# A change to a kernel

A Trainium2 kernel in raw Bass. Each change is traced through the code before it is run; then its result is given, and at the end why.

## The inputs

From the reference program:

~~~python
D_MODEL = 1024
BATCH = 1
SEQ = 512
DEPTH = 1
ATTN_GROUPS = ((128, 1), (512, 4), (2048, 16))
N_ATTN_GROUPS = len(ATTN_GROUPS)
ATTN_HEADS_PER_GROUP = 4
ATTN_HEAD_DIM = 128
ATTN_WIDTH = N_ATTN_GROUPS * ATTN_HEADS_PER_GROUP * ATTN_HEAD_DIM
ATTN_OUT_WIDTH = ATTN_HEADS_PER_GROUP * ATTN_HEAD_DIM
ROPE_THETA = 500000.0
ROPE_DIM = ATTN_HEAD_DIM // 4
MLSTM_HEADS = 4
MLSTM_WIDTH = D_MODEL
MLSTM_HEAD_DIM = MLSTM_WIDTH // MLSTM_HEADS
MLSTM_CHUNK = 64
CONV_WIDTH = 4
N_EXPERTS = 32
TOP_K = 4
D_FF = D_MODEL
SWIGLU_LIMIT = 7.0
SWIGLU_ALPHA = 1.702
MOE_BLOCK = 128
RMS_EPS = 1e-5
LN_EPS = 1e-5
IN_SPLIT_SIZES = (ATTN_WIDTH, ATTN_WIDTH, ATTN_WIDTH,
                  MLSTM_WIDTH, MLSTM_WIDTH, MLSTM_WIDTH,
                  MLSTM_WIDTH,
                  MLSTM_HEADS, MLSTM_HEADS,
                  D_MODEL, D_MODEL)
D_IN = sum(IN_SPLIT_SIZES)
kernel_name = 'hybrid_dilated_attn_mlstm_moe_block'
_drawn_inputs = setup_inputs
def setup_inputs(seed: int = 0) -> dict:
    key = jax.random.key(seed)
    ks = jax.random.split(key, 20)
    f32 = jnp.float32
    nrm = lambda k, shp: jax.random.normal(k, shp, f32)
    H = MLSTM_HEADS
    b_i = 0.1 * nrm(ks[5], (DEPTH, H))
    b_f = jnp.linspace(3.0, 6.0, H, dtype=f32)[None, :] + 0.1 * nrm(ks[6], (DEPTH, H))
    return {
        'x': nrm(ks[0], (BATCH, SEQ, D_MODEL)),
        'positions': (jnp.arange(SEQ, dtype=jnp.int32)[None, :]
                      + jax.random.randint(ks[1], (BATCH, 1), 0, 4096, dtype=jnp.int32)),
        'g_mix': 1.0 + 0.05 * nrm(ks[2], (DEPTH, D_MODEL)),
        'w_in': nrm(ks[3], (DEPTH, D_MODEL, D_IN)) * D_MODEL ** -0.5,
        'conv_qk': nrm(ks[4], (DEPTH, CONV_WIDTH, 2 * MLSTM_WIDTH)) * CONV_WIDTH ** -0.5,
        'b_if': jnp.concatenate([b_i, b_f], axis=-1),
        'g_mlstm_norm': 1.0 + 0.05 * nrm(ks[7], (DEPTH, MLSTM_WIDTH)),
        'w_attn_out': nrm(ks[8], (DEPTH, ATTN_OUT_WIDTH, D_MODEL)) * ATTN_OUT_WIDTH ** -0.5,
        'w_mlstm_out': nrm(ks[9], (DEPTH, MLSTM_WIDTH, D_MODEL)) * MLSTM_WIDTH ** -0.5,
        'w_mix_out': nrm(ks[10], (DEPTH, D_MODEL, D_MODEL)) * D_MODEL ** -0.5,
        'g_ffn': 1.0 + 0.05 * nrm(ks[11], (DEPTH, D_MODEL)),
        'w_router': nrm(ks[12], (DEPTH, D_MODEL, N_EXPERTS)) * D_MODEL ** -0.5,
        'b_router': 0.01 * nrm(ks[13], (DEPTH, N_EXPERTS)),
        'w_gate_up': nrm(ks[14], (DEPTH, N_EXPERTS, D_MODEL, 2 * D_FF)) * D_MODEL ** -0.5,
        'b_gate_up': 0.02 * nrm(ks[15], (DEPTH, N_EXPERTS, 2 * D_FF)),
        'w_down': nrm(ks[16], (DEPTH, N_EXPERTS, D_FF, D_MODEL)) * D_FF ** -0.5,
        'b_down': 0.02 * nrm(ks[17], (DEPTH, N_EXPERTS, D_MODEL)),
        'g_final': 1.0 + 0.05 * nrm(ks[18], (D_MODEL,)),
    }
def setup_inputs(seed=0):
    import zlib
    import numpy as np
    out = dict(_drawn_inputs(seed))
    spreads = {}
    factors = {'b_gate_up': 5.289, 'b_down': 6.091}
    for name, (base, spread) in spreads.items():
        noise = np.random.default_rng([zlib.crc32(name.encode()), seed]).standard_normal(out[name].shape)
        drawn = base * np.exp(spread * noise) if base else spread * noise
        out[name] = __import__('jax').numpy.asarray(drawn.astype(out[name].dtype))
    for name, factor in factors.items():
        out[name] = (out[name] * factor).astype(out[name].dtype)
    return out
~~~

## The kernel

This version passes the check below. Parts that the changes do not touch are left out, as marked.

~~~python
from contextlib import ExitStack
import numpy as np
import concourse.bass as bass
from concourse import mybir
F32 = mybir.dt.float32
F32R = mybir.dt.float32r
BF16 = mybir.dt.bfloat16
I32 = mybir.dt.int32
U32 = mybir.dt.uint32
ALU = mybir.AluOpType
ACT = mybir.ActivationFunctionType
AX = mybir.AxisListType
P = 128
# ... lines 14 to 24 left out
STOP = 9
# ... lines 26 to 45 left out
        self.nc, self.at, self.end = nc, start, end
    def tensor(self, name, shape, dt=F32):
        size = 1
        for n in shape[1:]:
            size *= n
        size = -(-size * (2 if dt == BF16 else 4) // 32) * 32
        assert self.at + size <= self.end, f"{name}: {self.at + size} of {self.end}"
        t = self.nc.alloc_sbuf_tensor_at(name, shape, dt, offset=self.at)
        self.at += size
        return t
def hybrid_block(nc, x, positions, g_mix, w_in, conv_qk, b_if, g_mlstm_norm, w_attn_out, w_mlstm_out, w_mix_out,
                 g_ffn, w_router, b_router, w_gate_up, b_gate_up, w_down, b_down, g_final, out):
    _, T, D = x.shape
    NT = T // P
    KD = D // P
# ... lines 61 to 63 left out
    H = 4
    G = 3
# ... lines 66 to 78 left out
    GA = MF + H
    GM = GA + D
# ... lines 81 to 93 left out
    late_split = Region(nc, keep.at, keep.at + 4 * D * 4)
    hres = keep.tensor("hres", [P, NT, D])
    router_xT = Region(nc, keep.at, keep.at + KD * T * 4)
    xh = keep.tensor("xh", [P, KD, T], F32R)
    router = Region(nc, keep.at, keep.at + KD * T * 4)
# ... lines 99 to 101 left out
    ident = keep.tensor("ident", [P, P])
# ... lines 103 to 114 left out
    chunk_a = Region(nc, router_xT.at - KD * T * 4, router_xT.at)
    chunk_b = Region(nc, router_xT.at, router_xT.at + 2 * D * 4)
    GMIX, GFFN, GMEM = TAPS * CT, TAPS * CT + KD, TAPS * CT + 2 * KD
    RING = 12 * F2 * 4
    mixed = Region(nc, keep.at, keep.at + RING)
    attT = mixed.tensor("attT", [P, H, T])
    memT = mixed.tensor("memT", [P, KD, T])
    mem = Region(nc, mixed.at, mixed.end)
# ... lines 123 to 125 left out
    mvraw = mem.tensor("mvraw", [P, 2, T])
# ... lines 127 to 131 left out
    sgo = mem.tensor("sgo", [P, 2, T])
# ... lines 133 to 145 left out
    pre = Region(nc, mixed.at, mixed.end)
# ... lines 147 to 153 left out
    norm = Region(nc, mixed.at, mixed.end)
# ... lines 155 to 157 left out
    att = Region(nc, mixed.at, mixed.end)
    qk = att.tensor("qk", [P, 2 * G, T])
    avraw = att.tensor("avraw", [P, G, T])
    vh = att.tensor("vh", [P, G, NT, P])
    SC = T + 2 * P
    sm = att.tensor("sm", [P, 2, SC])
    pr = att.tensor("pr", [P, 2, SC])
    pT = att.tensor("pT", [P, 6, P])
    rs = att.tensor("rs", [ROT, 2 * G, T])
    smax = att.tensor("smax", [P, 2, 4])
    brow = att.tensor("brow", [P, F2 + D])
    mrg = Region(nc, mixed.at, mixed.end)
    attR = mrg.tensor("attR", [P, H, T], F32R)
# ... lines 171 to 179 stand in the diff
    mergedT = tail.tensor("mergedT", [P, KD, T])
    wraw = tail.tensor("wraw", [P, 4, D])
    split0 = tail.tensor("split0", [P, 2, 2, D], F32R)
    split1 = late_split.tensor("split1", [P, 2, 2, D], F32R)
    fcol = tail.tensor("fcol", [P, 2])
    masks = Region(nc, keep.at + RING, tail.end)
# ... lines 186 to 188 left out
    start = Region(nc, pre.at, mixed.end)
# ... lines 190 to 196 left out
    exp_ring = Region(nc, keep.at, keep.at + RING)
    rests = Region(nc, exp_ring.at, exp_ring.end)
# ... lines 199 to 201 left out
    ex = Region(nc, keep.at + RING, nc.sbuf_usable_end)
# ... lines 203 to 243 left out
    with ctx:
        ps = ctx.enter_context(nc.psum_tensor("ps", [P, 8, BANK], F32))
# ... lines 246 to 260 left out
        m4_made, sines_done, num_out = sem("m4_made"), sem("sines_done"), sem("num_out")
        gate_mm, gate_abs, gate_ln, gate_rows, gate_T, gate_cols, nmb_mm, nmb_ready = (
            sem(n) for n in ("gate_mm", "gate_abs", "gate_ln", "gate_rows", "gate_T", "gate_cols", "nmb_mm", "nmb_ready"))
        w_used, proj_out = sem("w_used"), sem("proj_out")
        conv_ready, qk_ready, cols_ready, wexp_ready, mv_T, vN_ready, at_mm, at_ready, num_mm, hvar_ready, hstd_ready, hn_ready, hn_T, mem_ready = (
            sem(n) for n in ("conv_ready", "qk_ready", "cols_ready", "wexp_ready", "mv_T", "vN_ready", "at_mm", "at_ready",
                             "num_mm", "hvar_ready", "hstd_ready", "hn_ready", "hn_T", "mem_ready"))
        rot_ready, av_T, vh_ready, s_mm, smax_ready, exp_ready, pr_ready, pr_T, pT_act, pT_dve, pv_mm, att_ready = (
            sem(n) for n in ("rot_ready", "av_T", "vh_ready", "s_mm", "smax_ready", "exp_ready", "pr_ready", "pr_T", "pT_act",
                             "pT_dve", "pv_mm", "att_ready"))
        sg_ready, merged, mix_mm, h_ready = (sem(n) for n in ("sg_ready", "merged", "mix_mm", "h_ready"))
# ... lines 272 to 288 left out
        N_MEM, N_ATT, N_MRG = 8, 3 * G, 8
        ATT0 = N_MEM * H
        MRG0 = ATT0 + N_ATT * H
# ... lines 292 to 309 left out
        def _(sp):
# ... lines 311 to 324 left out
            for j, c in enumerate(mem_cols(0)):
# ... lines 326 to 330 left out
            with sp.Fori(1, H) as h:
                for j, c in enumerate([sp.snap(c) for c in mem_cols(h)]):
                    sp.wait_ge(w_split, N_MEM * h + j - 3)
                    load_tile(j % 4, c)
            for j, c in enumerate(att_cols(0)):
                sp.wait_ge(w_split, ATT0 + j - (3 if j < 3 else 2))
                load_tile(j % 3, c)
            sp.wait_ge(mem_ready, 2 * H)
# ... lines 339 to 341 left out
            with sp.Fori(1, H) as h:
                for j, c in enumerate([sp.snap(c) for c in att_cols(h)]):
                    sp.wait_ge(w_split, ATT0 + N_ATT * h + j - 2)
                    load_tile(j % 3, c)
            def merge_tiles(b, first=False):
                at = [P * (2 * b + u) + k0 for u in range(2) for k0 in (GA, GM, 0, 0)]
                if not first:
                    at = [sp.snap(a) for a in at]
                for u in range(2):
                    for j, w in enumerate((w_in_v, w_in_v, wa_v, wm_v)):
                        if j == 0:
                            sp.wait_ge(w_split, MRG0 + N_MRG * b + 4 * u - (2 if first and u == 0 else 3))
                        if j == 1:
                            sp.wait_ge(w_split, MRG0 + N_MRG * b + 4 * u)
                        load_tile(j, at[4 * u + j], w)
            merge_tiles(0, first=True)
# ... lines 358 to 360 left out
            with sp.Fori(1, KD // 2) as b:
                merge_tiles(b)
            sp.wait_ge(w_used, MIX0)
# ... lines 364 to 368 left out
            if STOP < 5:
                return
            sp.wait_ge(merged, KD)
            def load_gu(e, s):
                nc.sync.dma_start(guw[:, s, :], gu_v[:, bass.ds(e, 1), s, :].rearrange("p a n -> p (a n)")).then_inc(gu_in[s], DMA)
            def load_dn(e, s):
                nc.sync.dma_start(dnw[:, 2 * s:2 * s + 2, :],
                                  dn_v[:, bass.ds(e, 1), 2 * s:2 * s + 2, :].rearrange("p a k n -> p (a k) n")).then_inc(dn_in[s], DMA)
            def store_normed():
                for i in range(NT):
                    sp.wait_ge(hw_ready, i + 1)
                    nc.sync.dma_start(xn_v[:, i, :], xw2[:, i % 2, :]).then_inc(xn_stored[i], DMA)
            for s in range(3, KD):
                load_gu(0, s)
            for s in range(KD // 2 - 1):
                load_dn(0, s)
            sp.wait_ge(mix_mm, 2 * NT)
            for s in range(3):
                load_gu(0, s)
            load_dn(0, KD // 2 - 1)
            store_normed()
            for s in range(KD):
                sp.wait_ge(gu_used, s + 1)
                load_gu(1, s)
            with sp.Fori(2, E) as e:
                before = sp.snap(e - 1)
                for s in range(KD):
                    sp.wait_ge(gu_used, KD * (e - 1) + s + 1)
                    load_gu(e, s)
                for s in range(KD // 2):
                    sp.wait_ge(dn_used, (KD // 2) * (e - 2) + s + 1)
                    load_dn(before, s)
            for s in range(KD // 2):
                sp.wait_ge(dn_used, (KD // 2) * (E - 2) + s + 1)
                load_dn(E - 1, s)
            with sp.If(many(sp) > 0):
                with sp.Fori(1, NT) as b:
                    with sp.Fori(0, E) as e:
# ... lines 407 to 410 left out
                        for s in range(KD // 2):
                            sp.wait_ge(dn_used, (KD // 2) * (g_idx - 1) + s + 1)
                            load_dn(e, s)
# ... lines 414 to 423 left out
        def _(pool):
# ... lines 425 to 429 left out
            own.step(g.memset(ident[:], 0.0))
            table("ident", g.affine_select(out=ident[:], in_=ident[:], compare_op=ALU.not_equal, fill=1.0, base=0,
# ... lines 432 to 453 left out
            for j in range(N_MEM):
                rest(j, j % 4)
            pool.wait_ge(w_split, N_MEM)
# ... lines 457 to 467 left out
            with pool.Fori(1, H) as h:
# ... lines 469 to 472 left out
            pool.wait_ge(w_split, ATT0 + N_ATT)
# ... lines 474 to 508 left out
            def table_of(e, m):
                pool.wait_ge(meta_mm, m)
                g.tensor_copy(te[:], tbl[:, bass.ds(e, 1), :, :].rearrange("p a i v -> p (a i) v")).then_inc(te_ready, 1)
# ... lines 512 to 520 left out
            def scatter(e, gi):
# ... lines 522 to 525 left out
                g.indirect_dma_start(out=y_rows, out_offset=bass.IndirectOffsetOnAxis(ap=sidx[:, 0:1], axis=0),
# ... lines 527 to 538 left out
            with pool.Fori(2, E) as e:
# ... lines 540 to 544 left out
            with pool.If(many(pool) > 0):
                common, own = own, Chain(pool, pool_over)
                with pool.Fori(1, NT) as b:
                    with pool.Fori(0, E) as e:
# ... lines 549 to 558 left out
        def _(pe):
            mm, tr = nc.tensor.matmul, nc.tensor.transpose
            pe.wait_ge(tables, made["ident"])
            pe.wait_ge(vec_in, 4 * DMA)
            tr(ps[:, 7, 0:88], vrow[:, :], ident[0:88, 0:88]).then_inc(vecT_done, 1)
            pe.wait_ge(tables, made["rows"])
            tr(ps[:, 6, 0:1], frow[0:1, 0, :], ident[0:1, 0:1])
            tr(ps[:, 6, 1:2], frow[0:1, 1, :], ident[0:1, 0:1]).then_inc(vecT_done, 1)
            def transpose_rows(xw, ready, used, done, i):
                pe.wait_ge(ready, i + 1)
                for b in range(2):
                    if i >= 2:
                        pe.wait_ge(done, 2 * (i - 2) + b + 1)
                    for k in range(4):
                        last = tr(ps[:, 2 * (i % 2) + b, k * P:(k + 1) * P], xw[:, i % 2, (4 * b + k) * P:(4 * b + k + 1) * P], ident[:])
# ... lines 574 to 576 left out
            def product(out, wh, wl, rh, rl, nk):
                for k in range(nk):
                    mm(out, wh(k), rh[:, k, :], start=(k == 0), stop=False)
                    mm(out, wh(k), rl[:, k, :], start=False, stop=False)
                    last = mm(out, wl(k), rh[:, k, :], start=False, stop=(k == nk - 1))
# ... lines 582 to 585 left out
            def project(n, slot, bank, rh=xh, rl=xl, nk=KD):
                pe.wait_ge(w_split, n + 1)
                product(ps[:, bank, :], lambda k: split(slot)[:, 0, k * P:(k + 1) * P], lambda k: split(slot)[:, 1, k * P:(k + 1) * P],
                        rh, rl, nk).then_inc(w_used, 1)
            def mem_tile(h, j):
                n = N_MEM * h + j
                if not isinstance(h, int) or n >= 2:
                    pe.wait_ge(proj_out, n - 1)
                project(n, j % 4, j % 2)
            def mem_gates():
                pe.wait_ge(tables, made["ce"])
                pe.wait_ge(gate_rows, 2)
                for i in range(NT):
                    last = tr(ps[:, 5, i * 64:(i + 1) * 64], ce[:, i * P:(i + 1) * P], ident[0:64, 0:64])
                last.then_inc(gate_T, 1)
                for h in range(H):
# ... lines 602 to 608 stand in the diff
                    for u in range(2):
                        last = tr(ps[:, 2 + i // 2, (i % 2) * MDH + u * P:(i % 2) * MDH + (u + 1) * P],
                                  mvraw[:, u, i * P:(i + 1) * P], ident[:])
                    if i % 2:
                        last.then_inc(mv_T, 1)
                pe.wait_ge(qk_ready, h + 1)
                for j in range(NT):
                    pe.wait_ge(at_ready, NT * h + j - 1 if j > 0 else NT * h)
                    for c in range(2):
# ... lines 618 to 623 stand in the diff
                    if i >= 2:
                        pe.wait_ge(num_out, NT * h + i - 1)
# ... lines 626 to 631 stand in the diff
                        last = tr(ps[:, 2 + c, i * P:(i + 1) * P], hh[:, i, c * P:(c + 1) * P], ident[:])
                last.then_inc(hn_T, 1)
            for j in range(4):
                mem_tile(0, j)
            mem_gates()
            for j in range(4, N_MEM):
# ... lines 638 to 698 stand in the diff
                            pe.wait_ge(merged, 2 * b)
                            pe.wait_ge(am_split, 1 if j == 2 else 3)
                        project(MRG0 + N_MRG * b + 4 * u + j, j, 4 * u + j, rh, rl, nk)
# ... lines 702 to 709 stand in the diff
            for i in range(NT):
                for n in range(2):
                    if i >= 2:
                        pe.wait_ge(h_ready, 2 * (i - 2) + n + 1)
                    for k in range(KD):
                        if i == 0 and n == 0:
                            pe.wait_ge(wmix_in[k], DMA)
                        last = mm(ps[:, 4 + 2 * (i % 2) + n, :], mergedT[:, k, i * P:(i + 1) * P], (wmix0[:, k, n * BANK:(n + 1) * BANK] if k < KD - 2 else wmix1[:, k - KD + 2, n * BANK:(n + 1) * BANK]),
                                  start=(k == 0), stop=(k == KD - 1))
                    last.then_inc(mix_mm, 1)
            if STOP < 5:
# ... lines 721 to 724 left out
            for i in range(NT):
# ... lines 726 to 728 left out
                for k in range(KD):
                    last = mm(ps[:, 4, i * E:(i + 1) * E], xn2T[:, k, i * P:(i + 1) * P], wr[:, k, :], start=(k == 0), stop=(k == KD - 1))
# ... lines 731 to 733 left out
            for i in range(NT):
                for j in range(i):
                    mm(ps[:, 5, i * E:(i + 1) * E], onesb[:], memb[:, j, :], start=(j == 0), stop=False)
                mm(ps[:, 5, i * E:(i + 1) * E], tri[:], memb[:, i, :], start=(i == 0), stop=True)
            for j in range(NT):
                last = mm(ps[:, 5, NT * E:(NT + 1) * E], onesb[:], memb[:, j, :], start=(j == 0), stop=(j == NT - 1))
            last.then_inc(pos_mm, 1)
            GUB, DNB, TB0, TB1 = 0, 4, 7, 6
            def slots_of(m):
                pe.wait_ge(sel_ready, NT * (m + 1))
                for i in range(NT):
                    last = mm(ps[:, TB1, 0:4], sels[:, i, :], te[:, i, :], start=(i == 0), stop=(i == NT - 1))
                last.then_inc(meta_mm, 1)
            def rows_T(m, xi):
                pe.wait_ge(gathered, DMA * (xi + 1))
                for b, bank in enumerate((TB0, TB1)):
                    if b == 1:
                        pe.wait_ge(meta_ready, 2 * (m + 1))
                    for k in range(4):
                        last = tr(ps[:, bank, k * P:(k + 1) * P], xg[:, (4 * b + k) * P:(4 * b + k + 1) * P], ident[:])
                    last.then_inc(xg_T, 1)
            def gate_up(e, xi, gi):
                pe.wait_ge(xT_ready, 2 * (xi + 1))
                pe.wait_ge(up_read, gi)
                for n in range(4):
                    mm(ps[:, GUB + n, :], sel[:, bass.ds(e, 1), :].rearrange("p a s -> p (a s)"), bsp[:, n * BANK:(n + 1) * BANK],
                       start=True, stop=False)
                for k in range(KD):
                    pe.wait_ge(gu_split, KD * gi + k + 1)
                    for n in range(4):
                        cols = slice(n * BANK, (n + 1) * BANK)
                        mm(ps[:, GUB + n, :], xTh[:, k, :], guh[k % 4][:, cols], start=False, stop=False)
                        mm(ps[:, GUB + n, :], xTh[:, k, :], gul[:, k, cols], start=False, stop=False)
                    for n in range(4):
                        last = mm(ps[:, GUB + n, :], xTl[:, k, :], guh[k % 4][:, n * BANK:(n + 1) * BANK], start=False, stop=(k == KD - 1))
                    last.then_inc(gu_used, 1)
            def down(e, gi):
                pe.wait_ge(actT_ready, 2 * (gi + 1))
                pe.wait_ge(y_ready, 2 * gi)
                for n in range(2):
                    mm(ps[:, DNB + n, :], sel[:, bass.ds(e, 1), :].rearrange("p a s -> p (a s)"),
                       bsp[:, F2 + n * BANK:F2 + (n + 1) * BANK], start=True, stop=False)
                for k in range(KD):
                    if k % 2 == 0:
                        pe.wait_ge(dn_in[k // 2], DMA * (gi + 1))
                    for n in range(2):
                        last = mm(ps[:, DNB + n, :], actT[:, k, :], dnw[:, k, n * BANK:(n + 1) * BANK], start=False, stop=(k == KD - 1))
                    if k % 2:
                        last.then_inc(dn_used, 1)
            def act_rows_T(gi, xi):
                pe.wait_ge(act_ready, gi + 1)
                pe.wait_ge(xT_ready, 2 * (xi + 1))
                for b, bank in enumerate((TB0, TB1)):
# ... lines 787 to 807 left out
            with pe.Fori(2, E) as e:
                expert_turn(e)
            down(E - 1, E - 1)
            with pe.If(many(pe) > 0):
                with pe.Fori(1, NT) as b:
                    with pe.Fori(0, E) as e:
# ... lines 814 to 820 left out
        def _(sc):
# ... lines 822 to 835 left out
            nc.scalar.copy(wifh[:], wif[:]).then_inc(wif_round, 1)
            for n in range(2 * NT):
                sc.wait_ge(xt_ready, n + 1)
                nc.scalar.copy(xh[:, 4 * (n % 2):4 * (n % 2) + 4, (n // 2) * P:(n // 2 + 1) * P],
                               xt[:, n % 2, :].rearrange("p (k c) -> p k c", k=4)).then_inc(xh_ready, 1)
            def round_tile(slot, uses):
                sc.wait_ge(w_in_slot[slot], DMA * uses)
                nc.scalar.copy(split(slot)[:, 0, :], wraw[:, slot, :]).then_inc(rounded, 1)
            def next_of_mem(h, j):
                j = j + 3
                if j < N_MEM:
                    round_tile(j % 4, 2 * h + j // 4 + 1)
                else:
                    round_tile(j - N_MEM, 2 * h + 3)
            def next_of_att(h, j):
                j = j + 3
                if j < N_ATT:
                    round_tile(j % 3, 2 * H + 3 * h + j // 3 + 1)
                else:
                    round_tile(j - N_ATT, 2 * H + 3 * h + 4)
            def next_of_merge(b, t, last):
                t = t + 3
                if t >= N_MRG and last:
                    return
                if t >= N_MRG:
                    b, t = b + 1, t - N_MRG
                s = t % 4
                round_tile(s, (2 * H if s == 3 else 5 * H) + 2 * b + t // 4 + 1)
            round_tile(0, 1)
            round_tile(1, 1)
            sc.wait_ge(xw_ready, NT)
            round_tile(2, 1)
            sc.wait_ge(angle_ready, 2)
            a(rcos[:], ang[:, 1, :], ACT.Sin).then_inc(sines_ready, 1)
            a(rsin[:], ang[:, 2, :], ACT.Sin).then_inc(sines_ready, 1)
# ... lines 871 to 882 stand in the diff
                    sc.wait_ge(sines_done, 1)
# ... lines 884 to 902 stand in the diff
                    a(wexp[:, j, j * P:(j + 1) * P], nmd[:, j * P:(j + 1) * P], ACT.Exp, bias=ch[:, j:j + 1]).then_inc(wexp_ready, 1)
                    if j < NT - 1:
                        a(wexp[:, j, (j + 1) * P:T], nmb[:, bass.ds(h, 1), (j + 1) * P:T].rearrange("p a t -> p (a t)"),
                          ACT.Exp, bias=ch[:, j:j + 1]).then_inc(wexp_ready, 1)
                for b in range(2):
# ... lines 908 to 961 stand in the diff
            if STOP < 5:
                return
            for i in range(NT):
                if i:
                    sc.wait_ge(h_square, i)
# ... lines 967 to 970 left out
            def round_chunk(gi, k):
# ... lines 972 to 974 left out
                nc.scalar.copy(guh[k % 4][:], guw[:, k, :]).then_inc(gu_rounded, 1)
            def rows(xi):
                for b, bank in enumerate((7, 6)):
                    sc.wait_ge(xg_T, 2 * xi + b + 1)
                    nc.scalar.copy(xTh[:, 4 * b:4 * b + 4, :].rearrange("p k c -> p (k c)"), ps[:, bank, :]).then_inc(xTh_ready, 1)
            def sigmoid(gi):
                sc.wait_ge(gt_ready, gi + 1)
                a(sg[:], gt[:], ACT.Sigmoid, scale=SWIGLU_ALPHA).then_inc(sg_ready2, 1)
            def weighted(e, gi):
                sc.wait_ge(y_ready, 2 * gi)
                own.step(nc.scalar.copy(gcur[:], gate_of[:, bass.ds(e, 1)]))
# ... lines 986 to 989 left out
            def act_rows(gi):
                for b, bank in enumerate((7, 6)):
                    sc.wait_ge(act_T, 2 * gi + b + 1)
                    nc.scalar.copy(actT[:, 4 * b:4 * b + 4, :].rearrange("p k c -> p (k c)"), ps[:, bank, :]).then_inc(actT_ready, 1)
            def expert_turn(e, first=False, last=False):
# ... lines 995 to 1003 left out
                if not first:
# ... lines 1005 to 1012 left out
            expert_turn(0, first=True)
            expert_turn(1)
            with sc.Fori(2, E - 1) as e:
# ... lines 1016 to 1020 left out
            with sc.If(many(sc) > 0):
                common, own = own, Chain(sc, act_over)
                with sc.Fori(1, NT) as b:
                    with sc.Fori(0, E) as e:
# ... lines 1025 to 1040 left out
        def _(dve):
# ... lines 1042 to 1055 left out
            def x_rest(n):
                dve.wait_ge(xh_ready, n + 1)
                at = (slice(None), slice(4 * (n % 2), 4 * (n % 2) + 4), slice((n // 2) * P, (n // 2 + 1) * P))
                tt(xl[at], four(xt[:, n % 2, :]), xh[at], ALU.subtract).then_inc(xnT_ready, 1)
# ... lines 1060 to 1118 left out
            def mem_head(h, first=False):
                dve.wait_ge(wexp_ready, WEXPS * h)
                dve.wait_ge(mem_ready, 2 * h)
# ... lines 1122 to 1124 left out
                own.mark(v.tensor_copy(gmh[:], vecT[:, bass.ds(GMEM + 2 * h, 2)]))
                own.settle()
                dve.wait_ge(qk_ready, h)
                for j in range(4):
                    dve.wait_ge(proj_out, N_MEM * h + j + 1)
                    own.step(ts(cv[:, j, :], raw[:, j, 0:T], cwh[:, 0, j:j + 1], None, ALU.mult))
                    for t in range(1, TAPS):
# ... lines 1132 to 1134 left out
                        else:
                            ins.then_inc(conv_ready, 1)
                if first:
# ... lines 1138 to 1142 left out
                v.tensor_copy(ch[:], ceT[:, :, bass.ds(h, 1)].rearrange("p i a -> p (i a)")).then_inc(cols_ready, 1)
                v.tensor_copy(eh[:], expE[:, :, bass.ds(h, 1)].rearrange("p i a -> p (i a)")).then_inc(cols_ready, 1)
                tt(nmd[:].rearrange("p (i t) -> p i t", i=NT), nmb[:, bass.ds(h, 1), :].rearrange("p a (i t) -> p (a i) t", i=NT),
# ... lines 1146 to 1148 left out
                for j in range(NT):
                    dve.wait_ge(at_mm, NT * h + j + 1)
                    stt(AT[:, j, j * P:T], ps[:, 4 + j % 2, j * P:T], MK_SCALE, wexp[:, j, j * P:T],
                        ALU.mult, ALU.mult).then_inc(at_ready, 1)
                for i in range(NT):
# ... lines 1154 to 1158 left out
                    ts(hh[:, i, :], num[:, 0:MDH], den[:, 1, i:i + 1], None, ALU.mult).then_inc(num_out, 1)
                    dve.wait_ge(num_out, NT * h + i + 1)
# ... lines 1161 to 1172 left out
                for c in range(2):
                    stt(memT[:, bass.ds(2 * h + c, 1), :].rearrange("p a t -> p (a t)"), ps[:, 2 + c, :], gmh[:, c:c + 1], sgo[:, c, :],
                        ALU.mult, ALU.mult).then_inc(mem_ready, 1)
            own.begin(0, 36)
            mem_head(0, first=True)
            own.end(1)
            with dve.Fori(1, H) as h:
                own.begin(h - 1, 36)
                mem_head(h)
                own.end(H - 1)
            def att_head(h):
                dve.wait_ge(proj_out, ATT0 + N_ATT * h + 2 * G)
                swap = [(i + HALF) % ROT for i in range(ROT)]
                rows = qk[0:ROT, :, :]
                flat = lambda t: t.rearrange("p g t -> p (g t)")
                v.memset(tick[:], 0.0)
                own.step(v.stream_shuffle(flat(rs[:]), flat(rows), swap))
                own.mark(tt(rs[:], rs[:], rsin[:].unsqueeze(1).to_broadcast([ROT, 2 * G, T]), ALU.mult))
                own.step(tt(rows, rows, rcos[:].unsqueeze(1).to_broadcast([ROT, 2 * G, T]), ALU.mult))
                tt(rows, rows, rs[:], ALU.add).then_inc(rot_ready, 1)
                def masked(r):
                    dve.wait_ge(s_mm, NT * h + r + 1)
                    b = 2 + 2 * (r % 2)
                    v.memset(tick[:], 0.0)
                    own.step(v.tensor_tensor_reduce(out=sm[:, r % 2, :], in0=ps[:, b:b + 2, :].rearrange("p b t -> p (b t)")[:, 0:SC],
                                                    in1=amask[:, r, :], scale=1.0, scalar=NEG, op0=ALU.add, op1=ALU.max,
                                                    accum_out=smax[:, r % 2, 0:1]))
                    ts(smax[:, r % 2, 1:2], smax[:, r % 2, 0:1], -QK_SCALE, None, ALU.mult).then_inc(smax_ready, 1)
                def weights(r):
# ... lines 1202 to 1219 stand in the diff
                att_head(0)
                own.end(1)
                dve.wait_ge(tables, made["sel"])
                dve.wait_ge(brow_in, 6 * DMA)
                hi, lo = slice(64, P), slice(96, P)
                own.mark(v.tensor_copy(bsp[0:E], brow[0:E]))
# ... lines 1226 to 1230 left out
                with dve.Fori(1, H) as h:
                    own.begin(h - 1, 11)
                    att_head(h)
                    own.end(H - 1)
            if STOP < 4:
                return
            def merge_step(b):
                for u in range(2):
                    for j in range(2):
                        dve.wait_ge(w_used, MRG0 + N_MRG * b + 4 * u + 2 + j + 1)
                        dve.wait_ge(sg_ready, 4 * b + 2 * u + j + 1)
                        own.mark(tt(mgt[:, u, j, :], ps[:, 4 * u + 2 + j, :], sgm[:, u, j, :], ALU.mult))
                    own.settle()
                    tt(mergedT[:, bass.ds(2 * b + u, 1), :].rearrange("p a t -> p (a t)"), mgt[:, u, 0, :], mgt[:, u, 1, :],
                       ALU.add).then_inc(merged, 1)
            dve.wait_ge(am_round, 1)
            tt(attL[:], attT[:], attR[:], ALU.subtract).then_inc(am_split, 1)
            for c in range(2):
                dve.wait_ge(am_round, c + 2)
                at = (slice(None), slice(4 * c, 4 * c + 4))
                tt(memL[at], memT[at], memR[at], ALU.subtract).then_inc(am_split, 1)
            own.begin(0, 4)
            merge_step(0)
            own.end(1)
            with dve.Fori(1, KD // 2) as b:
                own.begin(b - 1, 4)
                merge_step(b)
# ... lines 1258 to 1264 left out
            if STOP < 5:
# ... lines 1266 to 1323 left out
            def selected(e, m):
                dve.wait_ge(meta_mm, m + 1)
                ts(idx_of[:, bass.ds(e, 1), :].rearrange("p a c -> p (a c)"), ps[:, 6, 1:3], float(ABSENT), None, ALU.add).then_inc(meta_ready, 1)
                v.tensor_copy(gate_of[:, bass.ds(e, 1)], ps[:, 6, 3:4]).then_inc(meta_ready, 1)
            def rows(xi):
                for b, bank in enumerate((7, 6)):
                    dve.wait_ge(xTh_ready, 2 * xi + b + 1)
                    part = (slice(None), slice(4 * b, 4 * b + 4))
                    tt(xTl[part], ps[:, bank, :].rearrange("p (k c) -> p k c", k=4), xTh[part], ALU.subtract).then_inc(xT_ready, 1)
# ... lines 1333 to 1428 left out
~~~

## The check

Each version is built for the chip and then run in the instruction-level simulator with its race detector on. The run must end, and the outputs must be finite and agree with the reference within bounds. A version can fail by a data race, a semaphore race, a deadlock, NaN or inf, wrong values, a read of memory that it has not written, or a refusal by the build. The simulator fills memory that was never written with NaN and refuses most reads of bytes that still belong to an earlier tile.

## Change 1, to the kernel above

~~~diff
--- before.py
+++ after.py
@@ -171,9 +171,10 @@
     attL = mrg.tensor("attL", [P, H, T], F32R)
     memR = mrg.tensor("memR", [P, KD, T], F32R)
     memL = mrg.tensor("memL", [P, KD, T], F32R)
-    sgm = mrg.tensor("sgm", [P, 2, 2, T])
     mgt = mrg.tensor("mgt", [P, 2, 2, T])
     wmix1 = mrg.tensor("wmix1", [P, 2, D])
+    assert att.at <= mrg.at
+    sgm = mrg.tensor("sgm", [P, 2, 2, T])
     mixw = Region(nc, keep.at, mixed.at)
     wmix0 = mixw.tensor("wmix0", [P, KD - 2, D])
     tail = Region(nc, keep.at + RING, nc.sbuf_usable_end)
@@ -602,7 +603,7 @@
                     if h >= 2:
                         pe.wait_ge(nmb_ready, h - 1)
                     mm(ps[:, 6 + h % 2, :], head_sel[:, h, :], gat[0:H, 1, :], start=True, stop=True).then_inc(nmb_mm, 1)
-            def mem_core(h):
+            def mem_core(h, following):
                 pe.wait_ge(proj_out, N_MEM * h + 6)
                 pe.wait_ge(mem_ready, 2 * h)
                 for i in range(NT):
@@ -618,6 +619,8 @@
                         last = mm(ps[:, 4 + j % 2, j * P:T], qkf[:, 2 + c, j * P:(j + 1) * P], qkf[:, c, j * P:T],
                                   start=(c == 0), stop=(c == 1))
                     last.then_inc(at_mm, 1)
+                    if j == 1:
+                        following(0)
                 pe.wait_ge(vN_ready, 2 * (h + 1))
                 for i in range(NT):
                     pe.wait_ge(at_ready, NT * h + i + 1)
@@ -626,6 +629,7 @@
                     for j in range(i + 1):
                         last = mm(ps[:, 6 + i % 2, 0:VN], AT[:, j, i * P:(i + 1) * P], vN[:, j, :], start=(j == 0), stop=(j == i))
                     last.then_inc(num_mm, 1)
+                following(1)
                 for i in range(NT):
                     pe.wait_ge(hn_ready, NT * h + i + 1)
                     for c in range(2):
@@ -638,61 +642,79 @@
                 mem_tile(0, j)
             pe.wait_ge(nmb_ready, H)
             pe.wait_ge(gate_cols, 2)
-            mem_core(0)
-            with pe.Fori(1, H) as h:
-                for j in range(N_MEM):
+            mem_core(0, lambda n: mem_tile(1, n))
+            with pe.Fori(1, H - 1) as h:
+                for j in range(2, N_MEM):
                     mem_tile(h, j)
-                mem_core(h)
-            def att_head(h):
-                for j in range(N_ATT):
-                    pe.wait_ge(proj_out, ATT0 + N_ATT * h + j - (1 if j else 0))
-                    if j < 2:
-                        pe.wait_ge(att_ready, NT * h)
-                    project(ATT0 + N_ATT * h + j, j % 3, j % 2)
-                for g in range(G):
-                    pe.wait_ge(proj_out, ATT0 + N_ATT * h + 2 * G + g + 1)
-                    for i in range(NT):
-                        src = avraw[:, g, i * P:(i + 1) * P] if g == 0 else avraw[:, g, i:T:NT]
-                        last = tr(ps[:, (6, 7, 5)[g], i * P:(i + 1) * P], src, ident[:])
-                    last.then_inc(av_T, 1)
+                mem_core(h, lambda n: mem_tile(h + 1, n))
+            for j in range(2, N_MEM):
+                mem_tile(H - 1, j)
+            def att_tile(h, j):
+                pe.wait_ge(proj_out, ATT0 + N_ATT * h + j - (1 if j else 0))
+                project(ATT0 + N_ATT * h + j, j % 3, j % 2)
+            def att_head(h, following):
                 def scores(r):
                     b = 2 + 2 * (r % 2)
-                    if r >= 2:
-                        pe.wait_ge(smax_ready, NT * h + r - 1)
+                    pe.wait_ge(smax_ready, NT * h + r - 1 if r else NT * h)
                     q = lambda g: qk[:, g, r:T:NT]
                     mm(ps[:, b, :], q(0), qk[:, G, :], start=True, stop=True)
                     mm(ps[:, b + 1, 0:P], q(1), qk[:, G + 1, r:T:NT], start=True, stop=True)
                     mm(ps[:, b + 1, P:2 * P], q(2), qk[:, G + 2, r:T:NT], start=True, stop=True).then_inc(s_mm, 1)
+                for j in range(4, N_ATT - 1):
+                    att_tile(h, j)
                 pe.wait_ge(rot_ready, h + 1)
                 scores(0)
+                pe.wait_ge(smax_ready, NT * h)
+                scores(1)
+                att_tile(h, N_ATT - 1)
+                pe.wait_ge(pT_act, NT * h)
+                pe.wait_ge(att_ready, NT * h)
+                for g, bank in enumerate((6, 7, 6)):
+                    pe.wait_ge(proj_out, ATT0 + N_ATT * h + 2 * G + g + 1)
+                    if g == 2:
+                        pe.wait_ge(vh_ready, G * h + 1)
+                    for i in range(NT):
+                        src = avraw[:, g, i * P:(i + 1) * P] if g == 0 else avraw[:, g, i:T:NT]
+                        last = tr(ps[:, bank, i * P:(i + 1) * P], src, ident[:])
+                    last.then_inc(av_T, 1)
+                scores(2)
+                scores(3)
                 pe.wait_ge(vh_ready, G * (h + 1))
-                scores(1)
                 for r in range(NT):
                     pe.wait_ge(pr_ready, NT * h + r + 1)
-                    pe.wait_ge(pT_dve, NT * h + r)
-                    pe.wait_ge(pT_act, NT * h + r)
                     for m in range(6):
+                        if m == 4:
+                            pe.wait_ge(att_ready, NT * h + r)
                         last = tr(ps[:, 6 + m // 4, (m % 4) * P:(m % 4 + 1) * P], pr[:, r % 2, m * P:(m + 1) * P], ident[:])
                         if m == 3:
                             last.then_inc(pr_T, 1)
                     last.then_inc(pr_T, 1)
-                    if r + 2 < NT:
-                        scores(r + 2)
+                    following(r)
                     pe.wait_ge(pT_act, NT * h + r + 1)
                     pe.wait_ge(pT_dve, NT * h + r + 1)
-                    if r >= 2:
-                        pe.wait_ge(att_ready, NT * h + r - 1)
                     for m in range(6):
                         v = vh[:, 0, m, :] if m < NT else vh[:, m - NT + 1, r, :]
-                        last = mm(ps[:, r % 2, 0:P], v, pT[:, m, :], start=(m == 0), stop=(m == 5))
+                        last = mm(ps[:, 7, (2 + r % 2) * P:(3 + r % 2) * P], v, pT[:, m, :], start=(m == 0), stop=(m == 5))
                     last.then_inc(pv_mm, 1)
-            if STOP >= 3:
-                att_head(0)
-                with pe.Fori(1, H) as h:
-                    att_head(h)
-            def merge_step(b):
+            def first_gates(r):
+                if r < 2:
+                    pe.wait_ge(proj_out, ATT0 + N_ATT * H)
+                    project(MRG0 + r, r, r)
+            mem_core(H - 1, lambda n: att_tile(0, n))
+            att_tile(0, 2)
+            att_tile(0, 3)
+            pe.wait_ge(mem_ready, 2 * H)
+            pe.wait_ge(at_ready, NT * H)
+            pe.wait_ge(num_out, NT * H)
+            att_head(0, lambda r: att_tile(1, r))
+            with pe.Fori(1, H - 1) as h:
+                att_head(h, lambda r: att_tile(h + 1, r))
+            att_head(H - 1, first_gates)
+            def merge_step(b, first=False):
                 for u in range(2):
                     for j, (rh, rl, nk) in enumerate(((xh, xl, KD), (xh, xl, KD), (attR, attL, H), (memR, memL, KD))):
+                        if first and u == 0 and j < 2:
+                            continue
                         if j < 2:
                             pe.wait_ge(sg_ready, 4 * b)
                         else:
@@ -702,8 +724,7 @@
             if STOP < 4:
                 return
             pe.wait_ge(att_ready, NT * H)
-            pe.wait_ge(mem_ready, 2 * H)
-            merge_step(0)
+            merge_step(0, first=True)
             with pe.Fori(1, KD // 2) as b:
                 merge_step(b)
             pe.wait_ge(merged, KD)
@@ -871,12 +892,21 @@
             sc.wait_ge(gate_abs, 1)
             own.step(a(gat[0:H, 2, :], gat[0:H, 2, :], ACT.Exp))
             a(gat[0:H, 2, :], gat[0:H, 2, :], ACT.Ln, bias=1.0).then_inc(gate_ln, 1)
-            def mem_head(h, first=False):
-                sc.wait_ge(conv_ready, 4 * h)
-                for j in range(4):
-                    sc.wait_ge(w_used, N_MEM * h + j + 1)
+            def mem_out(h, j):
+                sc.wait_ge(w_used, N_MEM * h + j + 1)
+                if j < 4:
+                    sc.wait_ge(conv_ready, 4 * h)
                     nc.scalar.copy(raw[:, j, TAPS - 1:], ps[:, j % 2, :]).then_inc(proj_out, 1)
-                    next_of_mem(h, j)
+                elif j < 6:
+                    sc.wait_ge(mv_T, 2 * h)
+                    nc.scalar.copy(mvraw[:, j - 4, :], ps[:, j % 2, :]).then_inc(proj_out, 1)
+                else:
+                    sc.wait_ge(mem_ready, 2 * h)
+                    a(sgo[:, j - 6, :], ps[:, j % 2, :], ACT.Sigmoid).then_inc(proj_out, 1)
+                next_of_mem(h, j)
+            def mem_head(h, following, first=False):
+                for j in range(2, 4):
+                    mem_out(h, j)
                 if first:
                     sc.wait_ge(gate_cols, 1)
                     a(expE[:], ceT[:, :, 32:32 + H], ACT.Exp).then_inc(gate_cols, 1)
@@ -884,19 +914,13 @@
                     for n in range(H):
                         sc.wait_ge(nmb_mm, n + 1)
                         nc.scalar.copy(nmb[:, n, :], ps[:, 6 + n % 2, :]).then_inc(nmb_ready, 1)
-                for u in range(2):
-                    sc.wait_ge(w_used, N_MEM * h + 4 + u + 1)
-                    sc.wait_ge(mv_T, 2 * h)
-                    nc.scalar.copy(mvraw[:, u, :], ps[:, u, :]).then_inc(proj_out, 1)
-                    next_of_mem(h, 4 + u)
+                for j in range(4, 6):
+                    mem_out(h, j)
                 sc.wait_ge(conv_ready, 4 * (h + 1))
                 sc.wait_ge(at_mm, NT * h)
                 a(qkf[:], cv[:], ACT.Silu).then_inc(qk_ready, 1)
-                for u in range(2):
-                    sc.wait_ge(w_used, N_MEM * h + 6 + u + 1)
-                    sc.wait_ge(mem_ready, 2 * h)
-                    a(sgo[:, u, :], ps[:, u, :], ACT.Sigmoid).then_inc(proj_out, 1)
-                    next_of_mem(h, 6 + u)
+                for j in range(6, 8):
+                    mem_out(h, j)
                 sc.wait_ge(cols_ready, 3 * (h + 1))
                 sc.wait_ge(at_ready, NT * h)
                 for j in range(NT):
@@ -908,54 +932,65 @@
                     sc.wait_ge(mv_T, 2 * h + b + 1)
                     sc.wait_ge(num_mm, NT * h)
                     nc.scalar.copy(vN[:, 2 * b:2 * b + 2, 0:MDH], ps[:, 2 + b, :].rearrange("p (i c) -> p i c", i=2)).then_inc(vN_ready, 1)
+                following(0)
                 sc.wait_ge(hvar_ready, h + 1)
                 a(mrs[:, 0, :], mrs[:, 0, :], ACT.Sqrt).then_inc(hstd_ready, 1)
-            mem_head(0, first=True)
-            with sc.Fori(1, H) as h:
-                mem_head(h)
-            def att_head(h):
-                for j in range(2 * G):
-                    sc.wait_ge(w_used, ATT0 + N_ATT * h + j + 1)
-                    nc.scalar.copy(qk[:, j, :], ps[:, j % 2, :]).then_inc(proj_out, 1)
-                    next_of_att(h, j)
-                for g in range(G):
-                    sc.wait_ge(w_used, ATT0 + N_ATT * h + 2 * G + g + 1)
-                    nc.scalar.copy(avraw[:, g, :], ps[:, g % 2, :]).then_inc(proj_out, 1)
-                    next_of_att(h, 2 * G + g)
-                for g in range(G):
-                    sc.wait_ge(av_T, G * h + g + 1)
-                    nc.scalar.copy(vh[:, g, :, :].rearrange("p i c -> p (i c)"), ps[:, (6, 7, 5)[g], :]).then_inc(vh_ready, 1)
+                following(1)
+            def att_out(h, j):
+                sc.wait_ge(w_used, ATT0 + N_ATT * h + j + 1)
+                dst = qk[:, j, :] if j < 2 * G else avraw[:, j - 2 * G, :]
+                nc.scalar.copy(dst, ps[:, j % 2, :]).then_inc(proj_out, 1)
+                next_of_att(h, j)
+            def att_head(h, following):
                 def weights(r):
                     sc.wait_ge(smax_ready, NT * h + r + 1)
                     a(pr[:, r % 2, :], sm[:, r % 2, :], ACT.Exp, bias=smax[:, r % 2, 1:2], scale=QK_SCALE,
                       accum_out=smax[:, r % 2, 2:3]).then_inc(exp_ready, 1)
+                for j in range(4, N_ATT - 1):
+                    att_out(h, j)
                 weights(0)
+                att_out(h, N_ATT - 1)
+                weights(1)
+                for g, bank in enumerate((6, 7, 6)):
+                    sc.wait_ge(av_T, G * h + g + 1)
+                    nc.scalar.copy(vh[:, g, :, :].rearrange("p i c -> p (i c)"), ps[:, bank, :]).then_inc(vh_ready, 1)
                 for r in range(NT):
-                    if r + 1 < NT:
-                        weights(r + 1)
                     sc.wait_ge(pr_T, 2 * (NT * h + r) + 1)
                     nc.scalar.copy(pT[:, 0:4, :].rearrange("p m c -> p (m c)"), ps[:, 6, :]).then_inc(pT_act, 1)
-            if STOP >= 3:
-                att_head(0)
-                with sc.Fori(1, H) as h:
-                    att_head(h)
-            if STOP < 4:
-                return
-            def merge_step(b, last=False):
+                    if r + 2 < NT:
+                        sc.wait_ge(pr_T, 2 * (NT * h + r + 1))
+                        weights(r + 2)
+                    following(r)
+            def gate_out(b, t, last=False):
+                sc.wait_ge(w_used, MRG0 + N_MRG * b + t + 1)
+                sc.wait_ge(merged, 2 * b)
+                a(sgm[:, t // 4, t % 4, :], ps[:, t, :], ACT.Sigmoid).then_inc(sg_ready, 1)
+                next_of_merge(b, t, last)
+            def merge_step(b, first=False, last=False):
                 for u in range(2):
-                    for j in range(2):
-                        sc.wait_ge(w_used, MRG0 + N_MRG * b + 4 * u + j + 1)
-                        sc.wait_ge(merged, 2 * b)
-                        a(sgm[:, u, j, :], ps[:, 4 * u + j, :], ACT.Sigmoid).then_inc(sg_ready, 1)
-                        next_of_merge(b, 4 * u + j, last)
+                    if not (first and u == 0):
+                        for j in range(2):
+                            gate_out(b, 4 * u + j, last)
                     for j in range(2, 4):
                         sc.wait_ge(w_used, MRG0 + N_MRG * b + 4 * u + j)
                         next_of_merge(b, 4 * u + j, last)
+            for j in range(2):
+                mem_out(0, j)
+            mem_head(0, lambda n: mem_out(1, n), first=True)
+            with sc.Fori(1, H - 1) as h:
+                mem_head(h, lambda n: mem_out(h + 1, n))
+            mem_head(H - 1, lambda n: att_out(0, n))
+            for j in range(2, 4):
+                att_out(0, j)
+            att_head(0, lambda r: att_out(1, r))
+            with sc.Fori(1, H - 1) as h:
+                att_head(h, lambda r: att_out(h + 1, r))
+            att_head(H - 1, lambda r: gate_out(0, r) if r < 2 else None)
             sc.wait_ge(att_ready, NT * H)
             nc.scalar.copy(attR[:], attT[:]).then_inc(am_round, 1)
             for c in range(2):
                 nc.scalar.copy(memR[:, 4 * c:4 * c + 4, :], memT[:, 4 * c:4 * c + 4, :]).then_inc(am_round, 1)
-            merge_step(0)
+            merge_step(0, first=True)
             with sc.Fori(1, KD // 2 - 1) as b:
                 merge_step(b)
             merge_step(KD // 2 - 1, last=True)
@@ -1202,18 +1237,24 @@
                     dve.wait_ge(exp_ready, NT * h + r + 1)
                     own.step(v.reciprocal(smax[:, r % 2, 3:4], smax[:, r % 2, 2:3]))
                     ts(pr[:, r % 2, :], pr[:, r % 2, :], smax[:, r % 2, 3:4], None, ALU.mult).then_inc(pr_ready, 1)
+                def probs_T(r):
+                    dve.wait_ge(pr_T, 2 * (NT * h + r + 1))
+                    v.tensor_copy(pT[:, 4:6, :].rearrange("p m c -> p (m c)"), ps[:, 7, 0:2 * P]).then_inc(pT_dve, 1)
+                def out(r):
+                    dve.wait_ge(pv_mm, NT * h + r + 1)
+                    v.tensor_copy(attT[:, bass.ds(h, 1), r:T:NT].rearrange("p a t -> p (a t)"),
+                                  ps[:, 7, (2 + r % 2) * P:(3 + r % 2) * P]).then_inc(att_ready, 1)
                 masked(0)
                 masked(1)
                 weights(0)
+                masked(2)
+                weights(1)
+                masked(3)
                 for r in range(NT):
+                    probs_T(r)
+                    out(r)
                     if r + 2 < NT:
-                        masked(r + 2)
-                    dve.wait_ge(pr_T, 2 * (NT * h + r + 1))
-                    v.tensor_copy(pT[:, 4:6, :].rearrange("p m c -> p (m c)"), ps[:, 7, 0:2 * P]).then_inc(pT_dve, 1)
-                    if r + 1 < NT:
-                        weights(r + 1)
-                    dve.wait_ge(pv_mm, NT * h + r + 1)
-                    v.tensor_copy(attT[:, bass.ds(h, 1), r:T:NT].rearrange("p a t -> p (a t)"), ps[:, r % 2, 0:P]).then_inc(att_ready, 1)
+                        weights(r + 2)
             if STOP >= 3:
                 dve.wait_ge(tables, made["amask"])
                 own.begin(0, 11)
~~~

### Trace

1. Hunks in order.
   - SBUF: `sgm` moves behind `wmix1`, with `assert att.at <= mrg.at`.
   - PE `mem_core` gains `following(0)` after score j=1 and `following(1)` after the num matmuls. These project tiles 0 and 1 of the next head (banks 0/1).
   - PE attention: `att_tile`, scores 0 to 3 ahead of the pr loop, av transposes in banks 6, 7, 6, `pv` in bank 7 columns 256:512, and `first_gates`.
   - `merge_step(0, first=True)` skips two gates, and its `mem_ready` wait moves earlier.
   - ACT: `mem_out`, `att_out` and `gate_out` in the matching order.
   - DVE: `probs_T` and `out`, with masked/weights reordered.

2. Space. `att` holds 12288 + 6144 + 6144 + 6144 + 6144 + 3072 + 12288 + 32 + 12288 = 64544 bytes. `mrg` before `sgm` holds 8192·2 + 16384·2 + 8192·2 = 65536, so the assert holds. With `sgm` the total is 73728. RING is 98304, less `attT` 8192 and `memT` 16384, which leaves exactly 73728. It fits to the byte.

3. `sgm` at 65536 to 73728 is written during the last attention head. Does it hit live bytes? Nothing in `att` reaches it. `mem` shares those bytes, but PE waited `mem_ready, 2 * H` before the attention tiles that precede the gates, and `gate_out` waits `w_used`. `mgt` and `wmix1` now lie over `rs` and `brow`. DVE, which writes `mgt`, has read both by then. The lines that load `wmix1` are left out.

4. Early mLSTM tiles, h=0. PE at j=1 runs tile 8: `proj_out >= 7` means tile 6 left bank 0, and `w_split >= 9`. Tile 8 is rounded by `next_of_mem(0, 5)`, which ACT reaches before its exponentials. ACT then copies `vN` and runs `mem_out(1, 0)`, which waits `w_used` 9 and `conv_ready` 4. DVE has therefore finished reading `raw`. Tile 9 waits `proj_out` 8 and was rounded by `next_of_mem(0, 6)`. ACT issues Sqrt before `following(1)`, so `hn_ready` and `hn_T` can advance. The middle trips, h=1 and h=2, have the same differences. No cycle arises.

5. Does splitting the loop lose or repeat a tile? Head 0 takes 0–7. Each core h in 0..2 takes tiles 0, 1 of h+1, the loop takes 2–7 of heads 1 and 2, and an explicit loop takes 2–7 of head 3. ACT: `mem_out` 0, 1 ahead, 2–7 in `mem_head`, then the followings. Orders match, so `rounded`, `w_used` and `proj_out` stay sequential.

6. Handover. In head 3, `att_tile(0, 0)` waits `proj_out` 32 and `att_tile(0, 1)` also 32. ACT writes `qk[:, 0:4]`, 8192 bytes at the start of the region that `mem` occupies. Is that still live? The first three declared lines of `mem` (123–125) are left out, so the tensor there is not shown. `raw`, four rows of T+3 floats (8240 bytes), would cover the range, and ACT has waited `conv_ready, 4 * (h + 1)`. No printed line shows a conflict. Tiles 4 and on come after PE's `mem_ready, 2 * H`, so their wider writes are ordered.

7. Next-head `qk` overwrite. `att_out(h + 1, 0..3)` writes `qk` in head h's loop. PE issues scores(2) and scores(3) before that loop. The Trainium skill's TensorE page states that matmuls start and complete in program order, so `w_used` of the later projection implies the score reads ended. Rotation ended at `rot_ready`.

8. Attention cycle check, any h. PE: tiles 4–7, scores 0 and 1, tile 8, av, scores 2 and 3. ACT: outs 4–7, weights 0, out 8, weights 1, three `vh` copies. DVE: masked 0, 1, weights 0, masked 2, weights 1, masked 3.
   - PE g=2 waits `vh_ready` 3h+1. ACT needs weights(1), which needs `smax_ready` 4h+2, available after scores(1).
   - masked(2) needs scores(2), whose own wait is `smax_ready` 4h+1; it stands behind the av transposes on PE.
   - r=0 needs `pr_ready` 4h+1. ACT's weights(2) waits both `pr_T` of r=0 and masked(2).
   - DVE weights(2) follows out(0), needed only at r=2.
   Nothing closes a loop.

9. Bank 7 now carries av g=1, transposes m=4, 5 and `pv`. Could PE write while DVE reads? Before m=4, PE waits `att_ready, NT * h + r`: 0 then 1, 2, 3 for head 0. Before `pv`, it waits `pT_dve` r+1. Before av, `att_ready, NT * h`. Before r=0, `vh_ready, G * (h + 1)`, which ends ACT's read. Each pairing is ordered. `pv`'s start flag clears the whole bank's bits, but the two transposes are already copied out and no other group is open.

10. Bank 6: av g=0 waits `pT_act, NT * h`, g=2 waits `vh_ready, G * h + 1`, and r+1 follows the `pT_act` wait of r. Banks 2–5: the smax waits 4h, 4h, 4h+1, 4h+2 cover both pairs. For head 0 the `at_ready`, `num_out` and `mem_ready` waits cover the mLSTM use. Banks 0/1 no longer hold `pv`, so dropping the `att_ready` wait is sound.

11. SBUF rings. `pr[:, 0]` at r=2 waits `pr_T` 2(4h+1), both halves. Next head's weights(1) follows out 8, whose `w_used` is after every older transpose. `sm[:, 0]` for masked(2) follows weights(0)'s `exp_ready`, and masked(3) follows weights(1). `pT` refills after `pr_T` of r+1, which PE issues after `pv` of r. The Chain count is 3 rotation + 4 masked + 4 weights = 11, matching `own.begin(h - 1, 11)`.

12. First gates. r=0, 1 wait `proj_out` ATT0+36, then use slots and banks 0, 1. Rounding came from `next_of_att(3, 6)` and `(3, 7)`; SP's slot 1 load needs `w_split` MRG0, tile 8, rounded at `next_of_att(3, 5)`. `gate_out` rounds t=3 and t=4; SP's slot 0 reload needs MRG0+1 only. Pool's order around its merge splits is partly left out; no printed line makes it wait for attention's end. The `merge_step` remainder starts at bank 2 after `att_ready, NT * H`; `sgm[:, t // 4, t % 4]` gives the same u, j.

13. Forecast. No fault found. The riskiest access is `att_out(0, 0)` writing `qk` over `mem` while head 3 finishes. `sc.wait_ge(conv_ready, 4 * (h + 1))` closes it provided `raw` lies there, which is not shown. The bank 7 sharing is closed by `att_ready, NT * h + r`. A pass is expected.

Verdict before the run: it passes the check (chance of passing: 80 in 100).

### Result

The version failed with a data race.

~~~text
RaceCondition: Single-core race (core 0)
WRITE(dnw_135) without proper synchronization with prior op READ(wmix1_115) which is PE instruction #2802, but this WRITE is only synchronized with PE instructions through #2795. The current op is SDMA packets on HWDGE queue of SP (qSPDynamicHW) engines 0,1,2,3,4,5,6,7,8,9,10,11,12,13,14,15 (#141 on engine 0).
Prior Instruction I-3679 :  PE Matmult wait:S[wmix_in6]>=16 out=[dt.float32@ps_set+2048:[[4096, 128], [1, 512]]] in=[dt.float32@wmix1_115_set:[[2048, 128], [1, 512]], dt.float32@mergedT_118_set+3072:[[4096, 128], [1, 128]]] start_tensor_calc=False stop_tensor_calc=False tile_size=(128, 128) tile_position=(0, 0) 
Current Instruction I-473 :  SP DMACopy out=[dt.float32@dnw_135_set+4096:[[8192, 128], [1024, 2], [1, 1024]]] in=[dt.float32@in_w_down_set+524288:[[1024, 128], [131072, 2], [1, 1024]]] queue=qSPDynamicHW mode=Copy oob_is_err=True cce_op=AluOpType.bypass single_packet=False ant_dge_precooked=True  update:S[dn_in2]+=16
~~~

## Trying a fix

SP's `load_dn(0, 2)` (it raises `dn_in2` and writes `dnw` rows 4 and 5) races PE's read of `wmix1` row 0, which waits `wmix_in6`. `mrg` starts 24576 bytes into RING. The change moved `wmix1` from 65536 to 57344 within it, so from ring bytes 90112–98304 to 81920–90112. With `guw` likely filling 65536 bytes and `dnw` the rest, that is slot 2 instead of slot 3. SP still holds back only slot 3 for `mix_mm`; slot 2 goes out after `merged, KD`, before the mix matmuls. The held slot must follow `wmix1`. Moving `wmix1` back would put `sgm` over live `att` bytes, since `att` needs 64544. Slot 3 now covers `sgm`, whose last reads precede the final `merged`. No other printed load has the slip.

~~~diff
--- before.py
+++ after.py
@@ -382,10 +382,10 @@
             for s in range(3, KD):
                 load_gu(0, s)
-            for s in range(KD // 2 - 1):
+            for s in (*range(KD // 2 - 2), KD // 2 - 1):
                 load_dn(0, s)
             sp.wait_ge(mix_mm, 2 * NT)
             for s in range(3):
                 load_gu(0, s)
-            load_dn(0, KD // 2 - 1)
+            load_dn(0, KD // 2 - 2)
             store_normed()
             for s in range(KD):
~~~

Slots 0, 1 and 3 load after `merged, KD`, and slot 2 after `mix_mm, 2 * NT`, when every read of `wmix1` has ended. Slot 3 overwrites only `sgm`, already read. Each slot has its own `dn_in`, incremented once as before, so the later counts and the space stay equal. The new risk is a left-out tensor in slot 3, or a later fault that the first hid; the expert code is otherwise unchanged. A pass is likely. Chance of passing: 90 in 100.

The patched version passed the check.

The run confirms that holding `load_dn(0, 2)` behind `mix_mm` ends the race and that slot 3 may load early; it was not run on a chip. The patch cures the fault and gives up no overlap: one slot is still held. The layout of `guw` and `dnw` was a guess at left-out lines. Before the patch slot 2 did not go out "before the mix matmuls": it was unordered with them, since SP waited for `merged, KD`, as PE did, and not for `mix_mm`. "over live `att` bytes" is false where `wmix1` alone moves back to the end: `sgm` then takes 57344 to 65536, and of `att` only `brow` lies there, whose printed read follows head 0. It holds for the old order, which puts `sgm` at 49152 over `smax`, still in use. `sgm` between `mgt` and `wmix1`, without the assert, is another place, untested.

## Why change 1 failed

In the passing kernel `wmix1` lay under `dnw` slot 3, the one slot that SP loads after `sp.wait_ge(mix_mm, 2 * NT)`. That wait protected it; slots 0 to 2 needed only `merged`. The rule that decides the case, that another queue's write needs a semaphore after the last read, comes from the code and the message; the Trainium skill says engines synchronise only through semaphores. A chip could multiply by expert weights instead of mixing weights (not run).

The trace in hindsight. Step 3 went wrong. It noted that "`mgt` and `wmix1` now lie over `rs` and `brow`" and examined who had used those bytes before. It never asked who takes them next. `exp_ring` is printed as a region over the same `keep.at` to `keep.at + RING`, and the unchanged SP code shows the reservation: three `load_gu` and only the last `load_dn` stand after `sp.wait_ge(mix_mm, 2 * NT)`. Three `load_gu` slots are 24576 bytes, the size of `wmix0`; one `load_dn` slot is 8192, the size of `wmix1` at the ring's end. The patched version restores that pairing by holding slot 2.

Step 2's sums of 64544, 65536 and 73728 are right, but a fit says nothing of lifetimes. Step 13 named `att_out(0, 0)` over `mem` as the riskiest access; neither run reported anything there.

To carry over. When a change reorders tensors inside an overlaid region, recompute the byte range of every tensor that slides, not only the one moved, and check each against the next users of those bytes, including unchanged prefetch DMAs whose waits were chosen for the old layout.
